# A change to a kernel

A Trainium2 kernel in Tile. Each change is traced through the code before it is run; then its result is given, and at the end why.

## The inputs

From the reference program:

~~~python
D_MODEL = 1024
BATCH = 1
SEQ = 256
DEPTH = 1
MIX_WIDTH = D_MODEL
MLA_WIDTH = MIX_WIDTH // 2
RET_WIDTH = MIX_WIDTH - MLA_WIDTH
MLA_HEADS = 4
MLA_NOPE_DIM = 128
MLA_ROPE_DIM = 64
MLA_QK_DIM = MLA_NOPE_DIM + MLA_ROPE_DIM
MLA_V_DIM = MLA_WIDTH // MLA_HEADS
MLA_Q_RANK = 256
MLA_KV_RANK = 128
Q_BLOCK = 128
RET_HEADS = 4
RET_HEAD_DIM = RET_WIDTH // RET_HEADS
RET_CHUNK = 128
MEM_TOKENS = 256
CROSS_HEADS = 4
CROSS_HEAD_DIM = D_MODEL // CROSS_HEADS
N_GROUPS = 4
EXPERTS_PER_GROUP = 8
N_EXPERTS = N_GROUPS * EXPERTS_PER_GROUP
TOP_K = 2
EXPERT_FF = 256
ROPE_BASE = 10000.0
EPS = 1e-6
NEG_INF = -1e30
IN_SPLITS = (MLA_Q_RANK, MLA_KV_RANK, MLA_ROPE_DIM, RET_WIDTH, RET_WIDTH, RET_WIDTH, RET_WIDTH)
IN_COLS = sum(IN_SPLITS)
DEPTH_2 = 2
HEAD_DIM = 64
FOX_HEADS = 8
FOX_WIDTH = FOX_HEADS * HEAD_DIM
POOL_GROUPS = 4
POOL_WINDOWS = (2, 4, 8, 16)
POOL_WIDTH = D_MODEL - FOX_WIDTH
POOL_GROUP_DIM = POOL_WIDTH // POOL_GROUPS
RWKV_HEADS = D_MODEL // HEAD_DIM
def setup_inputs(seed=0):
    out = dict(first_inputs(seed))
    for name, value in second_inputs(seed + 1).items():
        if name != "x":
            out[name + "_2"] = value
    return out
def setup_inputs(seed=0):
    import zlib
    import numpy as np
    out = dict(_drawn_inputs(seed))
    spreads = {}
    factors = {'mla_q_norm_g': 7.082,
     'mla_kv_norm_g': 8.0,
     'mla_q_qk_g': 8.0,
     'mla_k_qk_g': 8.0,
     'ret_gn_g': 13.815,
     'cross_norm_g': 8.0,
     'mem_norm_g': 4.01,
     'cross_q_qk_g': 4.271,
     'cross_k_qk_g': 4.673,
     'hy_f_bias_2': 21.808,
     'hy_q_gain_2': 118.944,
     'hy_k_gain_2': 123.4,
     'rw_k_k_2': 200.0,
     'rw_ln_b_2': 200.0,
     'moe_norm_g': 8.0,
     'router_b_group': 8.0,
     'router_b_expert': 8.0,
     'ffn_norm_2': 3.246,
     'hy_pool_scale_2': 33.063,
     'rw_w0_2': 3.654,
     'rw_w1_2': 8.0,
     'rw_w2_2': 8.0,
     'rw_a0_2': 2.776,
     'rw_a1_2': 3.354,
     'rw_a2_2': 3.321,
     'rw_k_a_2': 20.662,
     'rw_r_k_2': 2.979,
     'rw_ln_w_2': 44.842}
    for name, (base, spread) in spreads.items():
        noise = np.random.default_rng([zlib.crc32(name.encode()), seed]).standard_normal(out[name].shape)
        drawn = base * np.exp(spread * noise) if base else spread * noise
        out[name] = __import__('jax').numpy.asarray(drawn.astype(out[name].dtype))
    for name, factor in factors.items():
        out[name] = (out[name] * factor).astype(out[name].dtype)
    return out
~~~

## The kernel

This version passes the check below. Parts that the changes do not touch are left out, as marked.

~~~python
import math
from contextlib import ExitStack
from itertools import chain
import numpy as np
import concourse.bass as bass
import concourse.tile as tile
from concourse import mybir
F32 = mybir.dt.float32
F32R = mybir.dt.float32r
I32 = mybir.dt.int32
AF = mybir.ActivationFunctionType
ALU = mybir.AluOpType
AX = mybir.AxisListType
PSUM = bass.MemoryType.PSUM
P = 128
# ... lines 16 to 40 left out
    tt = np.arange(T)
# ... lines 42 to 81 left out
def pack(inp):
    r = {"cols": np.concatenate([np.asarray(inp[n]).reshape(-1, P).T for n, _ in COLS], axis=1)}
# ... lines 84 to 92 left out
    def __init__(self, b, nk, tag, bufs, pool=None):
# ... lines 94 to 111 left out
class Block:
    def __init__(self, ctx, tc, I, C, out, dbg=None, phases="ABCDEFG"):
        self.ctx, self.tc, self.nc, self.I, self.C, self.out = ctx, tc, tc.nc, I, C, out
# ... lines 115 to 117 left out
        self.wp = e(tc.tile_pool(name="wp", bufs=1))
# ... lines 119 to 153 left out
        elif "B" in phases:
            with self.right("pS") as self.sp:
# ... lines 156 to 174 left out
    def nm(self, s="t"):
        self.n += 1
        return f"{s}_{self.n}"
    def t(self, shape, tag, bufs=1, dt=F32):
# ... lines 179 to 181 left out
        return self.pp.tile([P, 512], F32, tag="s2", bufs=self.n2, name=self.nm("s2"))[:p, :n]
    def s4(self, n, p=P):
        return self.pp.tile([P, 1024], F32, tag="s4", bufs=self.n4, name=self.nm("s4"))[:p, :n]
    def psa(self, w=512):
        return self.pa.tile([P, 512], F32, tag="acc", name=self.nm("acc"))[:, :w]
    def psb(self, w=512, p=P):
        return self.pb.tile([P, 512], F32, tag="ps", name=self.nm("ps"))[:p, :w]
# ... lines 189 to 194 left out
    def mm(self, out, lhsT, rhs, start, stop):
        return self.nc.tensor.matmul(out, lhsT, rhs, start=start, stop=stop, skip_group_check=True)
# ... lines 197 to 203 left out
    def act(self, out, in_, func=AF.Copy, **kw):
        self.nc.scalar.activation(out, in_, func, **kw)
    def tt(self, out, a, b, op):
        self.nc.vector.tensor_tensor(out, a, b, op)
# ... lines 208 to 214 left out
    def rstd(self, ssq, scale, eps, bufs=2):
        n = ssq.shape[1]
        v = self.t([P, 16], "rs_v", 4)[:, :n]
        self.ts(v, ssq, scale, eps, ALU.mult, ALU.add)
# ... lines 219 to 276 left out
    def lin_tm(self, *a):
        for _ in self.lin_tm_g(*a):
# ... lines 279 to 281 left out
    def fill(self, n):
        for _ in range(n):
# ... lines 284 to 299 left out
        at = 0
# ... lines 301 to 310 left out
    def to_fm(self, src, nk, f, t, k0=0):
        for b in range(0, nk, 4):
# ... lines 313 to 316 left out
            pv = ps.rearrange("p (k c) -> p k c", k=m)
            self.split_to(*f.blk(k0 + b, m, t * P, (t + 1) * P), pv)
# ... lines 319 to 347 left out
    def ssq_heads(self, src, H, W):
# ... lines 349 to 351 left out
        self.nc.vector.tensor_reduce(ss, sq, AX.X, ALU.add)
        return ss
    def rope_tables(self):
# ... lines 355 to 367 left out
        self.ts(kk, kk, magic, op0=ALU.add)
# ... lines 369 to 372 left out
        for c in (c1, c2, c3):
            self.stt(ang, kk, -c, ang, ALU.mult, ALU.add)
# ... lines 375 to 381 left out
        self.ts(cos, cos, -2.0, 1.0, ALU.mult, ALU.add)
        self.sin, self.cos = sin, cos
    def rope(self, out, x, t, half, H, off):
        c = self.cos[:, t, off : off + half].unsqueeze(1).broadcast_to([P, H, half])
        s = self.sin[:, t, off : off + half].unsqueeze(1).broadcast_to([P, H, half])
# ... lines 387 to 394 left out
        self.tt(out[:, :, half:], o[:, :, half:], m[:, :, half:], ALU.add)
    def softmax(self, ps, n, H, scale, diag=None):
        if diag is None:
            src = ps
        else:
# ... lines 400 to 402 left out
            cb = self.k["causal"].unsqueeze(1).broadcast_to([P, H, P])
            self.tt(s[:, :, diag:], ps[:, :, diag:], cb, ALU.add)
            src = s
        mx = self.t([P, 8], "mx", 4)[:, :H]
        self.nc.vector.tensor_reduce(mx, src, AX.X, ALU.max)
# ... lines 408 to 418 left out
    def phase_a(self, x, with_memory):
        nc, I = self.nc, self.I
# ... lines 421 to 426 left out
        W = I["w_in"][0]
# ... lines 428 to 479 left out
    def lin_res(self, f, w, x, after=None, ts=(0, 1)):
        y = x
        def res(c):
            def go(t, ps):
                self.tt(y[:, t, c * 512 : (c + 1) * 512], ps, x[:, t, c * 512 : (c + 1) * 512], ALU.add)
# ... lines 485 to 490 left out
    def mla(self, cb, fc, gq, gk):
        nc, I = self.nc, self.I
# ... lines 493 to 499 left out
        for t in range(2):
# ... lines 501 to 505 left out
            pr = self.t([P, 1, 64], "prp", 2)
            self.rope(pr, pg.unsqueeze(1), t, 32, 1, 0)
            prs.append(pr)
            sps.append(sp)
        todo = []
        def put(dst, src, w, t, h0, H):
            ts_ = slice(t * P, (t + 1) * P)
# ... lines 513 to 533 left out
        def kv_evac(h0):
            def go(t, ps):
# ... lines 536 to 539 left out
                self.ts(ssk2, ssk, sps[t], op0=ALU.add)
# ... lines 541 to 565 left out
        def scores(t, h0):
            n = P * (t + 1)
            pv = self.psb(2 * n).rearrange("p (h n) -> p h n", h=2)
            qs = slice(t * P, (t + 1) * P)
            for j in range(2):
                h = h0 + 2 * j
                r = slice(h % 2 * 64, h % 2 * 64 + 64)
                self.mm(pv[:, j, :], qTn[:, h, qs], kTn[:, h, :n], True, False)
                self.mm(pv[:, j, :], qTr[r, h // 2, qs], kTr[r, h // 2, :n], False, True)
            return self.softmax(pv, n, 2, scale, t * P)
        def turn(p, t, h0):
            qs = slice(t * P, (t + 1) * P)
# ... lines 578 to 594 left out
    def units(self, scores, turn, us, n, after=None):
# ... lines 596 to 639 left out
    def head_norm(self, dst, gain, c, todo):
        def go(t, ps):
            pv = ps.rearrange("p (h w) -> p h w", h=2)
            r = self.rstd(self.ssq_heads(pv, 2, 256), 1.0 / 256, EPS)
            n = self.t([P, 512], "rr", 4)
            for h in range(2):
                self.stt(n[:, h * 256 : (h + 1) * 256], pv[:, h, :], r[:, h : h + 1], gain)
# ... lines 647 to 655 left out
    def memory(self):
        nc, I = self.nc, self.I
# ... lines 658 to 664 left out
        W = I["cross_w_kv"][0]
        todo = []
        box = {}
        class Lazy:
            def k(_, *a):
# ... lines 670 to 676 left out
    def phase_b(self, x):
        nc, I = self.nc, self.I
# ... lines 679 to 689 left out
        def scores(t, h0):
            qs = slice(t * P, (t + 1) * P)
            pv = self.psb(512).rearrange("p (h n) -> p h n", h=2)
            for j in range(2):
                for k in range(2):
                    self.mm(pv[:, j, :], qT[:, 2 * (h0 + j) + k, qs], self.ckT[:, 2 * (h0 + j) + k, :], k == 0, k == 1)
            return self.softmax(pv, T, 2, 256.0 ** -0.5)
        def turn(p, t, h0):
            qs = slice(t * P, (t + 1) * P)
# ... lines 699 to 716 left out
    def cross_out(self, o, x, after=None):
# ... lines 718 to 736 left out
    def phase_c(self, x, o):
        nc, I = self.nc, self.I
# ... lines 739 to 753 left out
        def half(c):
            sl = slice(c * 512, c * 512 + 512)
            for t in range(2):
                self.act(self.junk()[:, :512], x[:, t, sl], AF.Square, accum_out=ss[:, t, c : c + 1])
            for t in range(2):
# ... lines 759 to 761 left out
                pv = ps.rearrange("p (k c) -> p k c", k=4)
                if t:
                    nc.vector.tensor_copy(xT[t][:, 4 * c : 4 * c + 4, :], pv)
                else:
                    self.act(xT[t][:, 4 * c : 4 * c + 4, :], pv)
                for k in range(4 * c, 4 * c + 4):
                    self.mm(pl[:, t, :], xT[t][:, k, :], wr[:, k, :], k == 0 and t == 0, k == 7)
            if c == 0:
                for t in range(2):
                    nc.gpsimd.tensor_tensor(hm[t][:, sl], x[:, t, sl], gb[:, sl], ALU.mult)
# ... lines 772 to 775 left out
        else:
            with self.right("pS") as self.sp:
# ... lines 778 to 785 left out
        self.tt(s2, ss[:, :, 0], ss[:, :, 1], ALU.add)
# ... lines 787 to 789 left out
        for t in range(2):
            nc.gpsimd.tensor_tensor(hm[t], hm[t], r[:, t : t + 1].broadcast_to([P, D]), ALU.mult)
        lg = self.pp.tile([P, 2, 36], F32, name="lg")
        self.tt(lg, pl, r.unsqueeze(2).broadcast_to([P, 2, 36]), ALU.mult)
        route = self.route(lg, bb, iota)
        A = next(route)
        pp = self.psb(64).rearrange("p (t e) -> p t e", t=2)
# ... lines 797 to 800 left out
        self.ts(pos, A, -1e6, 1e6, ALU.mult, ALU.add)
        self.tt(pos, pos, pp, ALU.add)
        def slots(g):
            m = self.t([P, 2, 4, 32], "Pm", 2)
            es = slice(4 * g, 4 * g + 4)
            for t in range(2):
                self.tt(m[:, t], pos[:, t, es].unsqueeze(2).broadcast_to([P, 4, 32]), iota[:, :32].unsqueeze(1).broadcast_to([P, 4, 32]), ALU.is_equal)
# ... lines 808 to 811 left out
        self.ts(over, pp, 32.0, op0=ALU.is_ge)
        self.tt(over, over, G, ALU.mult)
        acc = [self.psa(512) for _ in range(4)]
        for g in range(8):
            if g == 4:
# ... lines 817 to 821 left out
                nc.vector.tensor_reduce(mx, cnt, AX.X, ALU.max)
# ... lines 823 to 827 left out
            es = slice(4 * g, 4 * g + 4)
            PG = self.t([P, 2, 4, 32], "PG", 2)
            for t in range(2):
                self.tt(PG[:, t], Pm[:, t], G[:, t, es].unsqueeze(2).broadcast_to([P, 4, 32]), ALU.mult)
# ... lines 832 to 871 left out
        for t in range(2):
            for n in range(2):
                sl = slice(n * 512, (n + 1) * 512)
                self.tt(x[:, t, sl], acc[2 * t + n], x[:, t, sl], ALU.add)
# ... lines 876 to 881 left out
    def overflow(self, x, hm, over):
        nc = self.nc
        W = self.I["experts"].rearrange("(g n h) p c -> g n h p c", n=12, h=2)
        ov = over.rearrange("p t (g e) -> p t g e", e=4)
        hT = [self.t([P, 8, P], "xs", 2) for _ in range(2)]
# ... lines 887 to 892 left out
        with self.tc.For_i(0, 8) as g:
            gd = bass.ds(g, 1)
            for e in range(4):
# ... lines 896 to 899 left out
                for b in range(2):
                    c0 = e % 2 * 512 + b * P
                    w = [self.t([P, D], "y", 2).rearrange("p (k f) -> p k f", k=8) for _ in range(2)]
                    for u in range(2):
                        nc.sync.dma_start(w[u], W[gd, 0:8, e // 2, :, c0 + 256 * u : c0 + 256 * u + P].rearrange("g n p f -> p (g n) f"))
                    pg, pu = self.psb(T), self.psb(T)
                    for ps, wt in zip((pg, pu), w):
# ... lines 907 to 910 left out
                    self.tt(h[:, b, :], h[:, b, :], pu, ALU.mult)
                for n in range(2):
# ... lines 913 to 915 left out
                    sl = slice(n * 512, (n + 1) * 512)
                    for t in range(2):
# ... lines 918 to 920 left out
                        self.stt(x[:, t, sl], ps, col[:, t : t + 1], x[:, t, sl], ALU.mult, ALU.add)
    def route(self, lg, bb, iota):
# ... lines 923 to 925 left out
        b2 = lambda ap, n: ap.unsqueeze(2).broadcast_to([P, 2, n])
        by4 = lambda ap: ap.rearrange("p t (g e) -> p t g e", g=4)
        of4 = lambda ap: ap.unsqueeze(3).broadcast_to([P, 2, 4, 8])
        def first_max(v, n, off, nm_):
            mx, oh = tl(nm_ + "m", 2), tl(nm_ + "o", 2, n)
            red(mx, v, AX.X, ALU.max)
            self.tt(oh, v, b2(mx, n), ALU.is_equal)
            self.tt(oh, oh, iota[:, off : off + n].unsqueeze(1).broadcast_to([P, 2, n]), ALU.mult)
            red(mx, oh, AX.X, ALU.max)
            self.tt(oh, oh, b2(mx, n), ALU.is_equal)
            return oh
        def softmax(v, n, nm_):
            mx, e, sm = tl(nm_ + "x", 2), tl(nm_ + "e", 2, n), tl(nm_ + "s", 2)
            red(mx, v, AX.X, ALU.max)
            self.tt(e, v, b2(mx, n), ALU.subtract)
            self.act(e, e, AF.Exp)
            red(sm, e, AX.X, ALU.add)
# ... lines 943 to 947 left out
        self.tt(gbi, gl, bb[:, :4].unsqueeze(1).broadcast_to([P, 2, 4]), ALU.add)
        gs = first_max(gbi, 4, 32, "gm")
        out = tl("gout", 2, 4)
        self.ts(out, gs, -NEG, NEG, ALU.mult, ALU.add)
        lm, sb = tl("lm", 2, 32), tl("sb", 2, 32)
        self.tt(by4(lm), by4(el), of4(out), ALU.add)
        self.tt(sb, lm, bb[:, 4:].unsqueeze(1).broadcast_to([P, 2, 32]), ALU.add)
        o1 = first_max(sb, 32, 36, "t1")
        self.stt(sb, o1, 2 * NEG, sb, ALU.mult, ALU.add)
        o2 = first_max(sb, 32, 36, "t2")
        A, G = tl("A", 2, 32), tl("G", 2, 32)
        self.tt(A, o1, o2, ALU.add)
# ... lines 960 to 963 left out
        red(gw, gp, AX.X, ALU.add)
# ... lines 965 to 967 left out
        red(sm, G, AX.X, ALU.add)
# ... lines 969 to 982 left out
    def lin_fm(self, *a):
        for _ in self.lin_fm_g(*a):
# ... lines 985 to 995 left out
    def phase_d(self, x):
        nc, I = self.nc, self.I
        I = {k[:-2]: v for k, v in I.items() if k.endswith("_2")}
# ... lines 999 to 1013 left out
        W = I["hy_w_in"][0]
# ... lines 1015 to 1017 left out
        def head_evac(dst, g):
            def go(t, ps):
                pv = ps.rearrange("p (h w) -> p h w", h=8)
                r = self.rstd(self.ssq_heads(pv, 8, 64), 1.0 / 64, EPS)
                n = self.t([P, 512], "hn", 4)
                nv = n.rearrange("p (h w) -> p h w", h=8)
                self.tt(nv, pv, r.unsqueeze(2).broadcast_to([P, 8, 64]), ALU.mult)
                self.tt(nv, nv, g.unsqueeze(1).broadcast_to([P, 8, 64]), ALU.mult)
# ... lines 1026 to 1028 left out
        def f_evac(t, ps):
            z = self.t([P, 8], "fz", 2)
            self.tt(z, ps, fb, ALU.add)
# ... lines 1032 to 1066 left out
        def scores(t, h0, par):
            n, H = P * (t + 1), 4 // (t + 1)
            qs = slice(t * P, (t + 1) * P)
            pv = self.psb(H * n).rearrange("p (h n) -> p h n", h=H)
            r = slice(64 * par, 64 * par + 64)
            for j in range(H):
                h = h0 + 2 * j + par
                self.mm(pv[:, j, :], qT[r, h // 2, qs], kT[r, h // 2, :n], True, False)
                self.mm(pv[:, j, :], sel[:, h * P : (h + 1) * P], nct[:, :n], False, True)
            return self.softmax(pv, n, H, 1.0, t * P)
        def turn(p, t, h0, par):
            H = 4 // (t + 1)
            hs = slice(h0 + par, h0 + 2 * H, 2)
# ... lines 1080 to 1100 left out
        for h0 in range(0, 8, 4):
            po = self.psb(512)
            for h in range(h0, h0 + 4):
                r = slice(h % 2 * 64, h % 2 * 64 + 64)
# ... lines 1105 to 1112 left out
    def phase_f(self, x):
        nc = self.nc
        I = {k[3:-2]: v[0] for k, v in self.I.items() if k.startswith("rw_")}
# ... lines 1116 to 1130 left out
        for b in range(4):
# ... lines 1132 to 1137 left out
            s = slice(2 * b, 2 * b + 2)
            self.tt(dF[:, s, 1:], hF[:, s, : T - 1], hF[:, s, 1:], ALU.subtract)
            self.ts(dF[:, s, 0:1], hF[:, s, 0:1], -1.0)
        def mix(i):
            f = self.new_f()
            for b in range(0, 8, 2):
                xm = self.s2(512).rearrange("p (k c) -> p k c", k=2)
                for k in range(2):
                    c = i * 8 + b + k
                    self.stt(xm[:, k, :], dF[:, b + k, :], mu[:, c : c + 1], hF[:, b + k, :], ALU.mult, ALU.add)
                self.split_to(*f.blk(b, 2), xm)
            return f
        def rows(ap, n, extra=None):
# ... lines 1151 to 1153 left out
            if extra is not None:
                nc.sync.dma_start(r[n : n + 1], extra.unsqueeze(0))
# ... lines 1156 to 1214 left out
        for t in range(2):
            for i in range(0, 8, 2):
# ... lines 1217 to 1219 left out
                pv = pc.rearrange("p (b c j) -> p b c j", b=2, c=2)
                for d, sc in ((ep, 1.0), (em, -1.0)):
                    self.act(d[:, i : i + 2, 2 * t : 2 * t + 2, :], pv, AF.Exp, scale=sc)
        Dc = self.pp.tile([P, 8, 3], F32, name="Dc")
        self.tt(Dc, ep[:, :, 0:3, 64], em[:, :, 1:4, 0], ALU.mult)
# ... lines 1225 to 1228 left out
        arx = lambda x_, sl: ar[:, sl, :, x_, :].rearrange("p i c t -> p (i c) t")
        for j in range(4):
            sl = slice(2 * j, 2 * j + 2)
            self.tt(arx(1, sl), arx(1, sl), fl(ep[:, sl, :, 1:65]), ALU.mult)
        v0 = k4("v0")
        UV = [None, None, k4("UV", "uv", 2), k4("UV", "uv", 2)]
        Ks = lambda q: slice(64 * q, 64 * q + 64)
        Us = lambda q: slice(64 - 64 * q, 128 - 64 * q)
        def v_evac(c):
            cs = slice(c * 512, c * 512 + 512)
            def go(t, ps):
                if t:
                    for q in range(2):
                        self.act(UV[2 + q][Ks(q), cs], ps[Ks(q)])
# ... lines 1243 to 1258 left out
        def k_evac(j, ps):
            sl = slice(2 * j, 2 * j + 2)
            sq, am, bo = self.s2(512), self.s2(512), self.s2(512)
            for b in range(2):
                i = 2 * j + b
                bs = slice(b * T, (b + 1) * T)
                self.act(sq[:, bs], ps[:, bs], AF.Square, scale=kkc[:, i : i + 1])
                self.act(kkF[:, i].rearrange("p c t -> p (c t)"), ps[:, bs], AF.Copy, scale=kkc[:, i : i + 1])
                self.ts(am[:, bs], av[:, i].rearrange("p c t -> p (c t)"), -1.0, kac[:, i : i + 1], ALU.add, ALU.mult)
# ... lines 1268 to 1271 left out
            self.act(nx, nr.unsqueeze(3).broadcast_to([P, 2, 4, 64]), AF.Sqrt)
# ... lines 1273 to 1276 left out
            kk = fl(kkF[:, sl])
            self.tt(kk, kk, p3(pn), ALU.mult)
            self.stt(arx(0, sl), kk, -1.0, fl(ep[:, sl, :, 0:64]), ALU.mult, ALU.mult)
            self.tt(kk, kk, fl(av[:, sl]), ALU.mult)
            self.tt(kk, kk, fl(em[:, sl, :, 1:65]), ALU.mult)
            self.stt(am, am, 1.0, ps, ALU.add, ALU.mult)
            self.tt(fl(kT[:, sl]), p3(am), fl(em[:, sl, :, 1:65]), ALU.mult)
            for b in range(2):
                i = 2 * j + b
                bs = slice(b * T, (b + 1) * T)
# ... lines 1287 to 1289 left out
        gt = [self.wp.tile([P, CW], F32, tag="w", bufs=NRAW, name=self.nm("gt")) for _ in range(2)]
        gs_ = []
        for b, n in ((0, P), (1, 32)):
            gs_.append(small_split(n))
            self.split_to(*gs_[b], gu[b])
        gss = [rows(I["g2"][b * P : b * P + n, :], n) for b, n in ((0, P), (1, 32))]
        for t in range(2):
            for c in range(2):
                po = self.psa(512)
                for b in range(2):
                    self.mm3(po, [q[:, t * P : (t + 1) * P] for q in gs_[b]], gss[b][c], b == 0, b == 1)
                self.act(gt[t][:, c * 512 : c * 512 + 512], po)
        Lc, Lo, Ll, Xl, XC = (k32(n) for n in ("Lc", "Lo", "Ll", "Xl", "XC"))
        nc.gpsimd.memset(Xl, 0.0)
        nc.gpsimd.memset(Xl.rearrange("p a b -> p (a b)")[:, 0 : 1024 : 33], 1.0)
        gm = c_["gmask"]
        for hh in range(2):
            rh = slice(64 * hh, 64 * hh + 64)
            for p in range(2):
                ps = self.psb(512).rearrange("p (n x) -> p n x", n=8)
                for q in range(2):
                    c = 2 * p + q
                    for i in range(8):
                        self.mm(ps[Us(q), i, :], bT[rh, i, c, :], ar[rh, i, c, 0, :], True, True)
                    for b in range(2):
                        r = slice(Us(q).start + 32 * b, Us(q).start + 32 * b + 32)
                        self.act(Lc[r, 16 * p + hh : 16 * p + 16 : 2, :], ps[r, :, 32 * b : 32 * b + 32])
        for hh in range(2):
            rh = slice(64 * hh, 64 * hh + 64)
            pl = self.psb(512).rearrange("p (n s) -> p n s", n=16)
            for p in range(2):
                for q in range(2):
                    r = slice(Us(q).start + 32, Us(q).start + 64)
                    for i in range(8):
                        self.mm(pl[r, 8 * p + i, :], ar[rh, i, 2 * p + q, 0, 32:64], bT[rh, i, 2 * p + q, 0:32], True, True)
                    self.act(Lo[r, 16 * p + hh : 16 * p + 16 : 2, :], pl[r, 8 * p : 8 * p + 8, :])
        nc.vector.transpose(Ll, Lc.rearrange("p n t -> p t n"))
        for s in range(31):
            n, m = 31 - s, s + 1
            pr = self.s2(n * m).rearrange("p (a b) -> p a b", a=n)
            self.tt(pr, Ll[:, m:, s : s + 1].broadcast_to([P, n, m]), Xl[:, s : s + 1, 0:m].broadcast_to([P, n, m]), ALU.mult)
            self.tt(Xl[:, m:, 0:m], Xl[:, m:, 0:m], pr, ALU.add)
        G = [k8(s).rearrange("p (h x) -> p h x", h=16) for s in (2, 3, 4, 0)]
        for c in range(4):
            nc.gpsimd.memset(G[c][Us(c % 2), :, 0:64], 0.0)
        def products(c):
            q = c % 2
            parts = (Ks(q), slice(0, 64)), (slice(0, P), slice(64, P))
            for hh in range(2):
                rh = slice(64 * hh, 64 * hh + 64)
                for i0 in (0, 4):
                    ps = self.psa(512).rearrange("p (n x) -> p n x", n=4)
                    for i in range(i0, i0 + 4):
                        self.mm(ps[Ks(q), i - i0, :], kT[rh, i, c, :], ar[rh, i, c, :, :].rearrange("p x t -> p (x t)"), True, True)
                        self.mm(ps[Us(q), i - i0, 64:], bT[rh, i, c, :], ar[rh, i, c, 1, :], True, True)
                    for r, cs_ in parts:
                        self.act(G[c][r, 2 * i0 + hh : 2 * i0 + hh + 7 : 2, cs_], ps[r, :, cs_])
                    yield
            for r, cs_ in parts:
                m = gm[r, P * q + cs_.start : P * q + cs_.stop].unsqueeze(1)
                nc.gpsimd.tensor_tensor(G[c][r, :, cs_], G[c][r, :, cs_], m.broadcast_to([m.shape[0], 16, 64]), ALU.mult)
        BK = [k4("BK") for c in range(3)]
        def turned(c):
            for i0 in (0, 4):
                ps = self.psa(512)
                for i in range(i0, i0 + 4):
                    for rows_, src in ((Us(c % 2), bT), (Ks(c % 2), kT)):
                        self.mm(ps[rows_, (i - i0) * P : (i - i0 + 1) * P], src[:, i, c, :], self.ident, True, True)
                self.act(BK[c][:, i0 * P : (i0 + 4) * P], ps)
                yield
        uv = k8(6)
        for c in range(2):
            UV[c] = uv[:, c * D : c * D + D]
            nc.gpsimd.tensor_copy(UV[c][Ks(c)], v0[Ks(c)])
        for c in range(4):
            nc.gpsimd.memset(UV[c][Us(c % 2)], 0.0)
        self.fillers(products(0), turned(0), products(1), turned(1), products(2), turned(2), products(3))
        self.fill(16)
        YC = k32("YC")
        nc.vector.transpose(XC.rearrange("p n t -> p t n"), Xl)
# ... lines 1370 to 1388 stand in the diff
        h8 = lambda ap: ap.rearrange("p (h c) -> p h c", h=8)
        for p in range(2):
            for hb in range(2):
                for q in range(2):
                    bq = bon[Ks(q), p, 8 * hb : 8 * hb + 8].unsqueeze(2).broadcast_to([64, 8, 64])
                    pool(h8(gb[p][hb][Ks(q)]), h8(UV[2 * p + q][Ks(q), hb * 512 : hb * 512 + 512]), bq, ALU.mult)
        for hb in range(2):
            sl = slice(hb * 512, (hb + 1) * 512)
            ln = [self.s2(512) for _ in range(2)]
            for n in range(2):
                nc.gpsimd.dma_start(ln[n], self.I["rowF"][n * D + hb * 512 : n * D + hb * 512 + 512].partition_broadcast(P))
            for p in range(2):
                pool(gb[p][hb], gb[p][hb], ln[1], ALU.add)
                pool(gb[p][hb], gb[p][hb], gt[p][:, sl], ALU.mult)
                pool(gt[p][:, sl], ln[0], gt[p][:, sl], ALU.mult)
        Rp = [k4("R") for q in range(2)]
        for q in range(2):
            nc.gpsimd.memset(Rp[q][Ks(q)], 0.0)
        Ss = [k4("S").rearrange("p (i v) -> p i v", i=8) for _ in range(3)]
# ... lines 1408 to 1414 stand in the diff
        hs_ = lambda h: slice(h * 64, h * 64 + 64)
        cs = lambda h: slice(h % 8 * 64, h % 8 * 64 + 64)
        for p in range(2):
            ys = [self.psa(512) for _ in range(2)]
            yss.append(ys)
            for q in range(2):
                c = 2 * p + q
                def with_state(out, x_, hb):
# ... lines 1423 to 1459 stand in the diff
                self.tt(z, z, gt[p][:, hb * 512 : hb * 512 + 512], ALU.mult)
                self.tt(z, z, gb[p][hb], ALU.add)
                self.to_fm(z, 4, o, p, 4 * hb)
            with self.tc.issue_after(inverse.ins):
                self.lin_res(o, I["w_o"], x, ts=(p,))
        self.n2, self.n4, self.nf, self.nw, self.sw = 8, 4, 4, 3, 1024
        return x
    def ffn(self, x, l):
        nc, I = self.nc, self.I
        self.nw = 5
        wg, wu, wd = (I[f"ffn_w_{n}_2"][l] for n in ("gate", "up", "down"))
        f = self.norm_fm([x[:, 0, :], x[:, 1, :]], self.col["ffn_norm_2"][:, 8 * l : 8 * l + 8])
        F = wg.shape[1]
        acc = [self.psa(512) for _ in range(4)]
        n = F // 256
        for c in range(n):
            pg, pu = self.psb(512), self.psb(512)
            for ps, w in ((pg, wg), (pu, wu)):
                for k0 in (0, 4):
                    self.fm_acc(ps, self.wsplit(self.wchunk(w, k0, 4, c * 256, 256)), f, k0, 4, 8)
            h = self.s2(512)
            self.act(h, pg, AF.Silu)
            self.tt(h, h, pu, ALU.mult)
            hv = h.rearrange("p (b c) -> p b c", b=2)
            h12 = self.split(hv, "h", 2)
            for b in range(2):
                w12 = self.wsplit(self.wchunk(wd, 2 * c + b, 1, 0, D))
                for t in range(2):
                    for m in range(2):
                        self.mm3(
                            acc[2 * t + m],
                            [h12[s][:, b, t * P : (t + 1) * P] for s in range(2)],
                            [w[:, m * 512 : (m + 1) * 512] for w in w12[0]],
                            c + b == 0,
                            c == n - 1 and b == 1,
                        )
        for t in range(2):
            for m in range(2):
                sl = slice(m * 512, (m + 1) * 512)
                self.tt(x[:, t, sl], acc[2 * t + m], x[:, t, sl], ALU.add)
        return x
    def group_norm(self, ps, H, W, eps):
        nc = self.nc
        st = self.t([P, 8, 6], "gst", 2)[:, :H, :]
        mv = self.t([P, 8, 2], "gmv", 2)[:, :H, :]
        for h in range(H):
            nc.vector.bn_stats(st[:, h, :], ps[:, h * W : (h + 1) * W])
        for h in range(H):
            nc.vector.bn_aggr(mv[:, h, :], st[:, h, :])
        r = self.rstd(mv[:, :, 1], 1.0, eps)
        y = self.s2(512)
        nb = self.t([P, 8], "gnb", 2)[:, :H]
        self.stt(nb, mv[:, :, 0], -1.0, r)
        for h in range(H):
            sl = slice(h * W, (h + 1) * W)
            if h % 2:
                self.ts(y[:, sl], ps[:, sl], r[:, h : h + 1], nb[:, h : h + 1], ALU.mult, ALU.add)
            else:
                self.act(y[:, sl], ps[:, sl], AF.Identity, scale=r[:, h : h + 1], bias=nb[:, h : h + 1])
        return y
_INS = """x mem positions w_in mla_w_uq mla_w_ukv w_out cross_w_q cross_w_kv cross_w_o ffn_w_gate_2 ffn_w_up_2 ffn_w_down_2 hy_w_in_2 hy_pool_w_2
hy_pool_scale_2 hy_w_out_2 rw_w_r_2 rw_w_k_2 rw_w_v_2 rw_w0_2 rw_w1_2 rw_w2_2 rw_a1_2 rw_a2_2 rw_g1_2 rw_g2_2 rw_w_o_2
router_b_group router_b_expert moe_norm_g hy_q_gain_2 hy_k_gain_2 hy_f_bias_2
router experts cols rowA rowB rowC rowD rowF""".split()
def kernel(**inputs):
    import concourse.bacc as bacc
    from concourse.bass_utils import run_bass_kernel_spmd
    nc = bacc.Bacc("TRN2", target_bir_lowering=False, num_devices=1)
    arrays, I, C = {}, {}, {}
    inputs = {k: np.asarray(v) for k, v in inputs.items()}
    inputs.update(pack(inputs))
    for name in _INS:
        a = np.ascontiguousarray(inputs[name])
        arrays[f"in_{name}_dram"] = a
        I[name] = nc.dram_tensor(f"in_{name}_dram", a.shape, mybir.dt.from_np(a.dtype), kind="ExternalInput").ap()
    for name, a in make_consts().items():
        arrays[f"c_{name}_dram"] = a
        C[name] = nc.dram_tensor(f"c_{name}_dram", a.shape, mybir.dt.from_np(a.dtype), kind="ExternalInput").ap()
    out = nc.dram_tensor("out_0_dram", (1, T, D), F32, kind="ExternalOutput").ap()
    with tile.TileContext(nc) as tc:
# ... lines 1540 to 1543 left out
~~~

## The check

Each version is built for the chip and then run in the instruction-level simulator with its race detector on. The run must end, and the outputs must be finite and agree with the reference within bounds. A version can fail by a data race, a semaphore race, a deadlock, NaN or inf, wrong values, a read of memory that it has not written, or a refusal by the build. The simulator fills memory that was never written with NaN and refuses most reads of bytes that still belong to an earlier tile. Tile gives a tile its slot at its first write; tiles of one tag take their slots in the order in which the code first writes them, while other ready work may be reordered; a deadlock over slots is found when the kernel is built. The race detector takes semaphore waits and drains, with what follows from them, as order. Queue order serves between TensorE's matmuls and transposes, except in the row-tile case below; on another engine it does not order a compute instruction's write after an earlier compute instruction's read, whatever the distance. It also counts as data races, when nothing orders them, two engines on one PSUM bank and 32-partition quadrant, reads included; two matmuls from different row tiles of one tiling mode into one bank and quadrant; and two Pool instructions in which different Q7 cores both read or both write the same 16 partitions, the cores being counted from each operand's start partition. A wait on an engine's compute instruction covers its earlier compute instructions. Most reads of SBUF or PSUM bytes last written under another tensor's name are refused, padding included.

## Change 1, to the kernel above

~~~diff
--- before.py
+++ after.py
@@ -1370,19 +1370,19 @@
         inverse = nc.vector.transpose(YC.rearrange("p n s -> p s n"), Xl.rearrange("p t s -> p s t"))
         X = [self.pp.tile([P, D], F32R, tag="f1", bufs=self.nf, name=self.nm("X")).bitcast(F32).rearrange("p (n t) -> p n t", n=16) for _ in range(2)]
         P1 = Ll
-        for q in range(2):
-            b0 = slice(Us(q).start, Us(q).start + 32)
-            b1 = slice(Us(q).start + 32, Us(q).start + 64)
-            for p in range(2):
-                ns = slice(16 * p, 16 * p + 16)
+        for p in range(2):
+            ns = slice(16 * p, 16 * p + 16)
+            for q in range(2):
+                b0 = slice(Us(q).start, Us(q).start + 32)
+                b1 = slice(Us(q).start + 32, Us(q).start + 64)
                 nc.gpsimd.memset(X[p][b1, :, 0:32], 0.0)
-                self.act(X[p][b0, :, 0:32], XC[b0, ns])
-                self.act(X[p][b1, :, 32:64], XC[b1, ns])
                 for lhs, rk_, rhs, dst in ((Lo, b1, XC, P1[b0, ns]), (YC, b0, P1, X[p][b0, :, 32:64])):
                     ps = self.psb(512).rearrange("p (n s) -> p n s", n=16)
                     for n in range(16):
                         self.mm(ps[b0, n, :], lhs[rk_, 16 * p + n, :], rhs[rk_, 16 * p + n, :], True, True)
                     nc.vector.tensor_copy(dst, ps[b0])
+                self.act(X[p][b0, :, 0:32], XC[b0, ns])
+                self.act(X[p][b1, :, 32:64], XC[b1, ns])
         self.fill(100)
         gb = [[self.s2(512) for _ in range(2)] for _ in range(2)]
         pool = nc.gpsimd.tensor_tensor
@@ -1408,7 +1408,7 @@
         for S1 in Ss:
             nc.gpsimd.memset(S1[0:64, :, 64:128], 0.0)
             nc.gpsimd.memset(S1[64:128, :, 0:64], 0.0)
-        Sc = self.pp.tile([P, 8, 64], F32, name="Sc")
+        Sc = [self.pp.tile([P, 4, 64], F32, name=f"Sc{hb}") for hb in range(2)]
         S = None
         o = self.new_f()
         yss = []
@@ -1423,37 +1423,38 @@
                     for i in range(4 * hb, 4 * hb + 4):
                         self.mm(out[:, (i - 4 * hb) * P : (i - 4 * hb + 1) * P], ar[:, i, c, x_, :], S[:, i, :], False, i == 4 * hb + 3)
                 for hb in range(2):
+                    sl = slice(hb * 512, hb * 512 + 512)
+                    heads = range(8 * hb, 8 * hb + 8)
                     pr = self.psb(512)
-                    for h in range(8 * hb, 8 * hb + 8):
+                    for h in heads:
                         self.mm(pr[Us(q), cs(h)], G[c][:, h, 0:64], UV[c][:, hs_(h)], h == 8 * hb, c == 0)
                     if c:
                         with_state(pr[Us(q)], 0, hb)
-                    self.act(Rp[q][Us(q), hb * 512 : hb * 512 + 512], pr[Us(q)])
-                for hb in range(2):
+                    self.act(Rp[q][Us(q), sl], pr[Us(q)])
                     pu = self.psb(512)
-                    for h in range(8 * hb, 8 * hb + 8):
+                    for h in heads:
                         self.mm(pu[Us(q), cs(h)], X[p][:, h, :], Rp[q][:, hs_(h)], True, True)
-                    nc.vector.tensor_copy(UV[c][Us(q), hb * 512 : hb * 512 + 512], pu[Us(q)])
-                if c < 3:
-                    pS = self.psb(512)
-                    for h in range(16):
-                        r = slice(64 * (h % 2), 64 * (h % 2) + 64)
-                        self.mm(pS[r, h // 2 * 64 : h // 2 * 64 + 64], BK[c][:, h * 64 : h * 64 + 64], UV[c][:, h * 64 : h * 64 + 64], True, True)
-                    pv = pS.rearrange("p (i v) -> p i v", i=8)
-                    if c:
-                        self.tt(Sc, pv, Sc, ALU.add)
-                        pv = Sc
-                    self.tt(Sc, pv, Dc[:, :, c].unsqueeze(2).broadcast_to([P, 8, 64]), ALU.mult)
-                    S1 = Ss[c]
-                    self.act(S1[0:64, :, 0:64], Sc[0:64])
-                    self.act(S1[64:128, :, 64:128], Sc[64:128])
+                    nc.vector.tensor_copy(UV[c][Us(q), sl], pu[Us(q)])
+                    if c < 3:
+                        i4 = slice(4 * hb, 4 * hb + 4)
+                        pS = self.psb(256)
+                        for h in heads:
+                            r = slice(64 * (h % 2), 64 * (h % 2) + 64)
+                            self.mm(pS[r, (h // 2 - 4 * hb) * 64 : (h // 2 - 4 * hb + 1) * 64], BK[c][:, h * 64 : h * 64 + 64], UV[c][:, hs_(h)], True, True)
+                        pv = pS.rearrange("p (i v) -> p i v", i=4)
+                        if c:
+                            self.tt(Sc[hb], pv, Sc[hb], ALU.add)
+                            pv = Sc[hb]
+                        self.tt(Sc[hb], pv, Dc[:, i4, c].unsqueeze(2).broadcast_to([P, 4, 64]), ALU.mult)
+                        self.act(Ss[c][0:64, i4, 0:64], Sc[hb][0:64])
+                        nc.vector.tensor_copy(Ss[c][64:128, i4, 64:128], Sc[hb][64:128])
                 for hb in range(2):
                     y = ys[hb][Ks(q)]
                     for h in range(8 * hb, 8 * hb + 8):
                         self.mm(y[:, cs(h)], G[c][:, h, 64:128], UV[c][:, hs_(h)], h == 8 * hb, c == 0)
                     if c:
                         with_state(y, 1, hb)
-                S = S1
+                S = Ss[c] if c < 3 else None
         for p in range(2):
             for hb in range(2):
                 z = self.group_norm(yss[p][hb], 8, 64, 64e-5)
~~~

### Trace

1. The diff, hunk by hunk.
   - Hunk 1a swaps the `q` and `p` loops around the `X` blocks. It touches `X[0]`, `X[1]` (tag `f1`), `P1` (the `Ll` tile) and PSUM tag `ps`.
   - Hunk 1b moves the two `self.act` copies from `XC` into `X[p]` after the matmul pairs.
   - Hunk 2 splits `Sc` [P,8,64] into `Sc0` and `Sc1`, each [P,4,64].
   - Hunk 3a fuses the `pr` and `pu` loops per `hb` and adds the names `sl` and `heads`.
   - Hunk 3b splits `pS` into one 256-column tile per `hb` and writes the upper half of `Ss[c]` on VectorE.
   - Hunk 3c replaces `S = S1` by `S = Ss[c] if c < 3 else None`.

2. Hunk 1a, shapes. `Us(0)` is 64:128, so b0 = 64:96 and b1 = 96:128. `Us(1)` is 0:64, so b0 = 0:32 and b1 = 32:64. The new trips (p,q) are (0,0), (0,1), (1,0), (1,1). For (0,0), the first pair multiplies `Lo[96:128]` by `XC[96:128]` into `ps[64:96]`, 16 blocks of 32 columns, and VectorE copies that to `P1[64:96, 0:16]`. The second pair reads `YC[64:96]` and `P1[64:96, 0:16]`, the bytes just written. Trip (1,1) writes and reads `P1[0:32, 16:32]`. No trip reads another trip's `P1` bytes, so the loop nest may be exchanged.

3. Do two row tiles meet in one bank? Row tile 96 fills the first `ps`, row tile 64 the second, and each comes from its own `psb` call. Two live tiles never share a bank. Reusing a slot waits for the VectorE copy, which itself waits for that tile's matmuls. Row tiles therefore do not overlap in a bank and quadrant.

4. Does `X` get its slots in a workable order? The first writes are the Pool memsets: `X[0]` at trip (0,0), `X[1]` at trip (1,0). The earlier order was also `X[0]` then `X[1]`, and no other `f1` first write stands among these lines. `o = self.new_f()` still follows.

5. Hunk 1b, coverage. For every q, `X[p]` receives b1 columns 0:32 (memset), b0 columns 32:64 (VectorE), b0 columns 0:32 and b1 columns 32:64 (ScalarE). Over both q that is all 128 partitions and 64 columns. The moved copies read `XC`, which nothing here writes, and their destinations are disjoint from the VectorE copy's. The first reader is `self.mm(pu..., X[p][:, h, :], ...)`, much later, and the tracked dependency on all three engines gives the waits. No unwritten byte of `X` is contracted.

6. Hunk 2, space and identity. The old tile took 8*64*4 = 2048 bytes per partition; the new ones take 1024 each, the same sum. Would they share one slot? They carry no explicit tag, and their names differ (`Sc0`, `Sc1`), as the `name=` of other untagged tiles does. If a common default tag were used with one buffer, `Sc1`'s first write would wait on `Sc0`, which lives until c = 2. The printed calls name such tiles individually (`name="Dc"`, `name="lg"`), which points to separate slots; the pool's default itself is not printed.

7. Hunk 3a, c=0, q=0, hb=0. `sl` is 0:512 and `heads` is 0..7. `pr[64:128, cs(h)]` fills columns 0:512, with start only at h=0. The Trainium skill's PSUM page states that such a start clears the bits of the bank in the written quadrants, so h=1..7 overwrite. ScalarE then writes `Rp[0][64:128, 0:512]`. The `pu` matmuls read `Rp[0][:, hs_(h)]`, columns 0:512: the upper half just written, the lower half zeroed by `nc.gpsimd.memset(Rp[q][Ks(q)], 0.0)`. Columns 512:1024 are not needed yet.

8. Same code, hb=1: `heads` is 8..15, `hs_` covers 512:1024, equal to `sl`. Does the earlier write of `UV[c][Us(q), 0:512]` disturb the second `pr`? That `pr` reads `UV[c][:, 512:1024]` only, still zero in the `Us(q)` rows. The fusion leaves its operands unchanged.

9. Middle trip, c=1 (p=0, q=1). `with_state(pr[0:64], 0, hb)` reads `S[:, i, :]` for i in 4*hb..4*hb+3, with `S` = `Ss[0]`. Each matmul writes 128 columns: (i-4*hb)*128, so 0:512 in all, on bits already set, and they add. `Rp[1][0:64]` is written and `Rp[1][64:128]` was zeroed. The c=2 trip reuses `Rp[0]`; its overwrite follows the c=0 reads by the tile's tracked dependency.

10. Hunk 3b, indices. For hb=0, h//2 runs 0..3 and columns are 0:256. For hb=1, h//2 runs 4..7, less 4, again 0:256. Even heads go to partitions 0:64 and odd to 64:128, so `pS` [P,256] is completely written. Each matmul has start true; that clears bits, not data, so earlier columns survive. All contract over 128 partitions. `UV[c][:, hs_(h)]` has its `Us(q)` rows from the VectorE copy just above and its `Ks(q)` rows from the value projection.

11. State arithmetic. At c=0, `Sc[hb] = pS * Dc[:, i4, 0]`; `Dc[:, i4, c]` is [P,4], broadcast to [P,4,64]. At c=1 and 2, `pS` is added to `Sc[hb]` first, then scaled in place. The first read of each `Sc[hb]` at c=1 follows its c=0 write. The recurrence matches the removed one per half. The add takes one tensor from PSUM, and the multiply's two SBUF inputs both start at partition 0.

12. `Ss[c]` writes: ScalarE covers 0:64, i4, 0:64; VectorE covers 64:128, i4, 64:128, with its source `Sc[hb][64:128]` at the same partitions. The other blocks are the memset zeros. Two hb trips cover i = 0..7. Both engines' writes touch disjoint SBUF bytes, and TensorE's next read depends on both plus the memsets.

13. Could PSUM slots deadlock? Per c the `ps` order is pr, pu, pS, pr, pu, pS. Each is freed by its own copy or `tt`, none of which needs a later `ps` tile. The `acc` tiles `ys` are first written after both hb trips, in the former order, and held as before.

14. Hunk 3c. The `y` matmuls with `with_state(y, 1, hb)` run before `S` is reassigned, so they still read `Ss[c-1]`. At c=3 no state is built, `S` is `Ss[2]` while used, then None; no printed line uses it or `S1` after. In `ys`, q=0 starts on partitions 0:64 and q=1 on 64:128, so one start clears no bits of the other.

15. Weighing. No certain fault was found. The riskiest new access is the `pu` read of `Rp[q][:, hs_(h)]` after only half of `Rp` is written, closed by `self.act(Rp[q][Us(q), sl], pr[Us(q)])` with the same 512 columns. What stays open is the default tag of `Sc0`/`Sc1`, which would show as a deadlock at the build. The forecast is a pass.

Verdict before the run: it passes the check (chance of passing: 88 in 100).

### Result

The version passed the check.

## Why change 1 passed

A near version deadlocked:

~~~text
DeadlockException: Deadlock detected!
Tile ws_2061_9955 (needed by I-9957, InstTensorCopy from kernel.py::233) is waiting for a slot of tag 'w1' of pool 'pF' (bufs=3); all of that tag's slots are held by ws_2054_9935, ws_2056_9939, ws_2059_9951.
Tile w_2074_9999 (needed by I-10000, InstDMACopy from kernel.py::242) is waiting for a slot of tag 'w' of pool 'wp' (bufs=5); all of that tag's slots are held by gt_1892_8701, gt_1893_8702, w_2058_9949, w_2063_9965, w_2068_9981.
Tile Sc_9491 (needed by I-9559, InstTensorTensor from kernel.py::207) is waiting for a slot of tag 'Sc' (without tag= or offset=, a tile's tag is its name) of pool 'pF' (bufs=1); all of that tag's slots are held by Sc_9490.
[cut]
~~~

From that version to this one:

~~~diff
--- before.py
+++ after.py
@@ -1409,5 +1409,5 @@
             nc.gpsimd.memset(S1[0:64, :, 64:128], 0.0)
             nc.gpsimd.memset(S1[64:128, :, 0:64], 0.0)
-        Sc = [self.pp.tile([P, 4, 64], F32, name="Sc") for _ in range(2)]
+        Sc = [self.pp.tile([P, 4, 64], F32, name=f"Sc{hb}") for hb in range(2)]
         S = None
         o = self.new_f()
~~~

The riskiest point is the split of `Sc`. Both halves live together: in trip c=0, `Sc[0]` is written and then `Sc[1]`, and c=1 and c=2 read both again in `self.tt(Sc[hb], pv, Sc[hb], ALU.add)`. They therefore need two slots. `name=f"Sc{hb}"` gives them.

The near version had `name="Sc"` twice. Its message states the deciding rule: "without tag= or offset=, a tile's tag is its name", with `bufs=1`. `Sc_9491` then waits for the slot that `Sc_9490` holds.

`Sc_9490` has accesses up to c=2. Likely cycle: at c=1, `with_state(pr[Us(q)], 0, 1)` needs the half of `Ss[0]` made from `Sc[1]`. The c=2 `pr` tile of hb=0 comes later in tag `ps`, so the last use of `Sc_9490` cannot be reached. The `w1` and `w` waits in the message are likely stalled weight work; the cut message does not print the whole cycle.

Apart from the names, the fused loop's ranges agree. Heads `8*hb` to `8*hb+7` fill `sl` of `Rp` before `pu` reads it. `pS` covers 4 state blocks, 256 columns. The Pool memsets supply the zero blocks of `Ss[c]`.

On a chip. No chip run of this version is shown, and a pass in the simulator leaves that open.

The trace in hindsight. The forecast was right. Step 6 decided it: it asked whether the halves share one slot and pointed to the names `Sc0` and `Sc1`, but rested on an analogy with `name="Dc"` and left the default open. The message settles that: the tag is the name. Step 13 is false in "Per c the ps order is pr, pu, pS, pr, pu, pS": at c=3 there is no `pS`, only pr, pu, pr, pu; the conclusion stands, since that trip takes fewer tiles. Steps 7 to 12 recount correctly. Step 10's value-projection rows for c=0 and c=1 rest on left-out lines, since `v0` is written there; for c=2 the write `self.act(UV[2 + q][Ks(q), cs], ps[Ks(q)])` is printed, and c=3 has no `pS`.

To carry over. When one long-lived untagged tile is split into several that are live together across loop trips, check that each has its own name or tag, or that the shared tag has a slot for each.
